# A change to a kernel

A Trainium2 kernel in raw Bass. Each change is traced through the code before it is run; then its result is given, and at the end why.

## The inputs

From the reference program:

~~~python
D_MODEL = 1024
BATCH = 1
SEQ = 512
DEPTH = 1
CHUNK = 64
N_META = 16
Q_BLOCK = 128
EPS = 1e-6
NEG_INF = -1e30
ROPE_BASE = 10000.0
FOX_HEADS = 8
FOX_HEAD_DIM = D_MODEL // (2 * FOX_HEADS)
FOX_WIDTH = FOX_HEADS * FOX_HEAD_DIM
MLA_HEADS = 8
MLA_NOPE_DIM = 64
MLA_ROPE_DIM = 32
MLA_V_DIM = D_MODEL // (2 * MLA_HEADS)
MLA_Q_RANK = D_MODEL // 4
MLA_KV_RANK = D_MODEL // 8
MLA_QK_DIM = MLA_NOPE_DIM + MLA_ROPE_DIM
MLA_WIDTH = MLA_HEADS * MLA_V_DIM
D_MIX = FOX_WIDTH + MLA_WIDTH
IN_SPLITS = (FOX_WIDTH, FOX_WIDTH, FOX_WIDTH, FOX_HEADS, FOX_WIDTH,
             MLA_Q_RANK, MLA_KV_RANK, MLA_ROPE_DIM, MLA_WIDTH)
D_IN = sum(IN_SPLITS)
CTX_LEN = 256
GRID_W = 64
D_MIX_2 = D_MODEL
HEAD_DIM = 64
ATT_HEADS = 8
ATT_KV_HEADS = 2
GQA_GROUP = ATT_HEADS // ATT_KV_HEADS
D_ATT = ATT_HEADS * HEAD_DIM
D_ATT_KV = ATT_KV_HEADS * HEAD_DIM
ATT_SCALE = HEAD_DIM ** -0.5
ROPE_THETA = 10000.0
ROPE_PAIRS = HEAD_DIM // 4
RWKV_HEADS = 8
RWKV_HEAD = 64
D_DECAY_LORA = 64
def setup_inputs(seed=0):
    out = dict(first_inputs(seed))
    for name, value in second_inputs(seed + 1).items():
        if name != "x":
            out[name + "_2"] = value
    return out
def setup_inputs(seed=0):
    import zlib
    import numpy as np
    out = dict(_drawn_inputs(seed))
    spreads = {}
    factors = {'q_norm': 4.3,
     'kv_norm': 2.828,
     'ctx_2': 4.161,
     'c_ctx_2': 3.316,
     'b_ada_2': 7.604,
     'q_gain_2': 8.0,
     'k_gain_2': 8.0,
     'decay_up_2': 8.0,
     'iclr_a0_2': 5.594,
     'iclr_up_2': 3.306,
     'k_k_2': 3.521,
     'k_a_2': 3.224,
     'lnx_g_2': 8.0,
     'lnx_b_2': 54.134,
     'ln1_b_2': 2.947,
     'ln2_b_2': 2.918}
    for name, (base, spread) in spreads.items():
        noise = np.random.default_rng([zlib.crc32(name.encode()), seed]).standard_normal(out[name].shape)
        drawn = base * np.exp(spread * noise) if base else spread * noise
        out[name] = __import__('jax').numpy.asarray(drawn.astype(out[name].dtype))
    for name, factor in factors.items():
        out[name] = (out[name] * factor).astype(out[name].dtype)
    return out
~~~

## The kernel

This version passes the check below. Parts that the changes do not touch are left out, as marked.

~~~python
from contextlib import ExitStack
import concourse.bass as bass
from concourse import mybir
F32 = mybir.dt.float32
U32 = mybir.dt.uint32
BF16 = mybir.dt.bfloat16
ALU = mybir.AluOpType
ACT = mybir.ActivationFunctionType
AX = mybir.AxisListType.X
P = 128
D = 1024
KT = D // P
# ... lines 13 to 19 left out
EXP, CAP = 16, 64
# ... lines 21 to 30 left out
for _name, _w in (("ident", 128), ("ident2", 64), ("causal", 128), ("mcos", 80), ("msin", 80),
# ... lines 32 to 45 left out
VEC = {}
# ... lines 47 to 52 left out
(LOAD, FIRST, PROJ1, FOX, MLAPREP, MLA, OUT1, MOD, PROJ2, QTURN, GQA, RWKV, RWPOST, OUT2, ROUTE, EXPERTS,
 FINAL) = range(17)
N_SCAN = 27
LIVES = [
    ("kept", KEPT, LOAD, FINAL), ("const", NCONST - KEPT, LOAD, RWPOST), ("vec", NVEC, LOAD, FINAL), ("small", 624, LOAD, FINAL),
# ... lines 58 to 70 left out
    ("mod", 96, LOAD, FINAL), ("csil", 16, LOAD, PROJ1), ("adarow", 4 * 512, LOAD, PROJ1), ("ctx", 2 * D, MLA, MOD), ("lnx", 6 * D, OUT1, MOD),
# ... lines 72 to 76 left out
    ("rT", 4 * SEQ, PROJ2, RWPOST), ("kT", 4 * TOK2, PROJ2, RWPOST), ("vT", 4 * TOK2, PROJ2, RWPOST),
    ("wal", TOK2, PROJ2, RWKV), ("gl", TOK2, PROJ2, RWPOST),
    ("mixT2", 4 * 512, GQA, OUT2),
    ("kkT", 4 * TOK2, PROJ2, RWKV), ("kksq", 4 * TOK2, PROJ2, PROJ2), ("kkn", TOK2, PROJ2, QTURN),
    ("lora", 2 * 512, GQA, RWKV), ("gateup", 512, GQA, RWPOST), ("scanc", NSCANC, GQA, RWKV),
    ("yacc", 4 * 512, RWKV, RWPOST), ("scan", N_SCAN * 512, RWKV, RWPOST), ("rwT", 4 * 512, RWKV, OUT2),
] + [
# ... lines 84 to 89 stand in the diff
    ("sg", 512 * 2, EXPERTS, EXPERTS), ("hidT", 2 * 512, EXPERTS, EXPERTS),
    ("ypair", 2 * D, EXPERTS, EXPERTS),
]
NHALF = 128 + 128 + 64
DMA_SCRATCH = 2048
MAXF = (229344 - DMA_SCRATCH - 128) // 4 - RING * SLOT - 64 - NHALF // 2
def place():
    def order(t):
        return t[0] != "xring", t[0] not in ("kept", "vec", "small", "mod"), first.index(t[0]) if t[0] in first else 99, -(t[3] - t[2]), -t[1]
# ... lines 99 to 147 left out
for _e in range(EXP + 1):
    EXP_ORDER += [("gu", _e, 0)] * (_e < EXP) + [("down", _e - 1, 0)] * (_e > 0) + [("gu", _e, 1)] * (_e < EXP)
# ... lines 150 to 159 left out
def unit_list(w):
    def cols(m, lo, n):
        return (m[:, lo:lo + n].rearrange("(k p) n -> p k n", p=P), m.shape[0] // P, n)
    def rows(m, half):
        return m.rearrange("(p k) n -> p k n", k=KT)[:, 4 * half:4 * half + 4, :], 4, D
# ... lines 165 to 177 left out
            units += [rows(w["exp_w_gate_2"][0, e], n), rows(w["exp_w_up_2"][0, e], n)]
        else:
            units += [rows(w["exp_w_down_2"][0, e], n) for n in range(2)]
    return units
STAGES = {
# ... lines 183 to 199 stand in the diff
        ("R1b", 0), ("an", 1), ("ab", 1), ("U0", 0), ("tX0", 1), ("Z1", 1), ("T", 0), ("x1", 1),
        ("rows", 1), ("U1", 0), ("Z2", 1), ("tX1", 1), ("dS1", 0), ("dS2", 0), ("x2", 1), ("lora", 2),
        ("Z3", 1), ("tX2", 1), ("y1", 0), ("x3", 1), ("ak", 1), ("tX3", 1), ("Z4", 1), ("y2", 0),
        ("vnT", 1), ("y3", 0), ("xt4", 1), ("R1a", 1),
    ),
# ... lines 205 to 219 left out
TILES = (1, 2, 0, 3)
# ... lines 221 to 245 left out
def program(nc, w, out):
    at, top = place()
    with ExitStack() as ctx:
# ... lines 249 to 252 left out
        PS = ctx.enter_context(nc.psum_tensor("PS", [P, 8 * BANK], F32))
# ... lines 254 to 256 left out
        def sem(name):
            if name not in sems:
                sems[name] = ctx.enter_context(nc.semaphore(name))
            return sems[name]
        def stage(name):
            return sem(next(k for k, v in STAGES.items() if name in v))
        def after(name):
            return stage(name), next(v.index(name) + 1 for v in STAGES.values() if name in v)
        def T(name, lo=0, n=None, p=(0, P)):
            off, size = at[name]
            assert lo + (size - lo if n is None else n) <= size, name
            return arena[p[0]:p[1], off + lo:off + (size if n is None else lo + n)]
# ... lines 269 to 279 left out
        def small(n):
            small_at[0] += n
            assert small_at[0] <= 624
            return T("small", small_at[0] - n, n)
        def bank(b, lo=0, n=BANK, p=(0, P)):
            return PS[p[0]:p[1], b * BANK + lo:b * BANK + lo + n]
        def bc(ap, n):
            return ap.unsqueeze(2).broadcast_to([ap.shape[0], ap.shape[1], n])
        def rep(ap, n):
            return ap.unsqueeze(1).broadcast_to([ap.shape[0], n, ap.shape[1]])
# ... lines 290 to 296 left out
        ln2 = ring[:, XSLOTS[(6 * EXP - 6) % XN], 0:2 * D]
# ... lines 298 to 303 left out
        bn_parts = small(12).rearrange("p (c n) -> p c n", n=6)
        bn_both = small(2)
        ln_var, ln_std, ln_rstd, ln_nb = (small(22) for _ in range(4))
        st_sum, st_nmean, st_ss, st_var, st_std, st_rstd, st_nb = (small(6) for _ in range(7))
        nbias, rsum, rinv = (small(32) for _ in range(3))
        gss, gstd, grs = small(44), small(44), small(44)
        mss, mstd, mrs = small(10), small(10), small(10)
        omsc = small(32)
        kah, kao = small(4), small(4)
# ... lines 313 to 318 stand in the diff
        phase_n = {}
        def phase_leave(e):
            e.drain()
            e.sem_inc(sem("phase_left"), 1)
            phase_n[e] = phase_n.get(e, 0) + 1
# ... lines 324 to 330 left out
            def link(ins):
                n[0] += 1
                ins.then_inc(sem(name), 1)
                e.wait_ge(sem(name), n[0])
                return ins
# ... lines 336 to 360 left out
        def _(sp):
            sp.dma_start(T("kept"), w["consts"][:, 0:KEPT]).then_inc(sem("ident_loaded"), 16)
            sp.dma_start(T("vec"), w["vecs"]).then_inc(sem("vec_loaded"), 16)
            xin = T("xin").rearrange("p (t d) -> p t d", d=D)
            sp.dma_start(xin[0:META, 4, :], w["meta"]).then_inc(sem("x_loaded4"), 16)
            sp.dma_start(xin[:, 0, :], w["x"][0, 0:P, :]).then_inc(sem("x_loaded0"), 16)
            for i, (src, k, n) in enumerate(units[:U_EXP]):
                if i == 1:
                    for t in range(1, 4):
                        sp.dma_start(xin[:, t, :], w["x"][0, t * P:(t + 1) * P, :]).then_inc(sem(f"x_loaded{t}"), 16)
                if i == RING:
                    sp.dma_start(T("const"), w["consts"][:, KEPT:NCONST]).then_inc(sem("const_loaded"), 16)
                if i >= RING:
                    sp.wait_ge(*last_read(i - RING))
                if i == UNIT_OF["cqkv"]:
                    sp.dma_start(unit(i)[:, :, 416:424], w["w_in"][0][:, 1536:1544].rearrange("(k p) n -> p k n", p=P))\
                        .then_inc(sem("flog_loaded"), 16)
                sp.dma_start(unit(i)[:, :, 0:416] if i == UNIT_OF["cqkv"] else unit(i), src).then_inc(loaded(i)[0], 16)
            for x, (src, _, _) in enumerate(units[U_EXP:]):
                slot = XSLOTS[x % XN]
                if x >= XN:
                    sp.wait_ge(*last_read(U_EXP + x - XN))
                elif slot == SCAN_SLOT:
                    for name, n in SCAN_TOTAL.items():
                        sp.wait_ge(sem(name), n)
                    sp.dma_start(T("x2"), x1_dram).then_inc(sem("x1_back"), 16)
# ... lines 387 to 392 stand in the diff
                elif slot < 8:
                    sp.wait_ge(sem("phase_left"), 4 * 7)
                elif slot == 8:
                    sp.wait_ge(sem("y_done"), 8)
                else:
                    for i, t in enumerate(TILES):
                        sp.wait_ge(sem("xn_ready"), i + 1)
                        sp.dma_start(xn_dram[t * P:(t + 1) * P, :], T("xn", t * D, D)).then_inc(sem("xn_saved"), 16)
                    sp.wait_ge(sem("phase_left"), 4 * 8)
                    sp.wait_ge(sem("rows_in"), 16)
                sp.dma_start(unit(U_EXP + x), src).then_inc(loaded(U_EXP + x)[0], 16)
            sp.wait_ge(sem("down_half"), EXP - 1)
            sp.dma_start(ln2, w["ln2"].broadcast_to([P, 2 * D])).then_inc(sem("ln2_loaded"), 16)
            for i, t in enumerate((0, 2, 1, 3)):
                sp.wait_ge(sem("out_ready"), i + 1)
                sp.dma_start(out[0, t * P:(t + 1) * P, :], T("x2").rearrange("p (t d) -> p t d", d=D)[:, t, :])\
                    .then_inc(sem("out_stored"), 16)
            sp.wait_ge(sem("out_stored"), 64)
        def tile_stats(dve, link, src, i, name):
            dve.bn_stats(bn_parts[:, 0, :], src[:, 0:512])
            link(dve.bn_stats(bn_parts[:, 1, :], src[:, 512:1024]))
            link(dve.bn_aggr(bn_both, bn_parts))
            dve.tensor_scalar(ln_var[:, i:i + 1], bn_both[:, 1:2], LN_EPS, None, ALU.add)\
                .then_inc(stage(f"{name}_var"), 1)
            dve.wait_ge(*after(f"{name}_std"))
            link(dve.reciprocal(ln_rstd[:, i:i + 1], ln_std[:, i:i + 1]))
            link(dve.scalar_tensor_tensor(out=ln_nb[:, i:i + 1], in0=bn_both[:, 0:1], scalar=-1.0,
                                          in1=ln_rstd[:, i:i + 1], op0=ALU.mult, op1=ALU.mult))
# ... lines 421 to 510 left out
        def att_act(act, kind):
            for i in range(PAIRS + 3):
                if i >= 3:
# ... lines 514 to 517 left out
                    act.activation(factor[:, G % 2, :], bank(7, P, P), ACT.Copy).then_inc(sem("factor_out"), 1)
                if i < PAIRS:
                    G, qt = BASE[kind] + i, i // 4
                    for r in range(2):
# ... lines 522 to 525 left out
                        act.activation(probs[kind][:, G % 2, r, 0:att_width(kind, qt)], att_scores(kind, qt, r), ACT.Exp,
                                       bias=nbias[:, m:m + 1], accum_out=rsum[:, m:m + 1])\
# ... lines 528 to 568 left out
        def att_pool(pool, kind, gate):
            for p in range(PAIRS):
# ... lines 571 to 575 left out
                if gate is None:
                    pool.tensor_copy(to, bc(rinv[:, 2 * p:2 * p + 2], 64)).then_inc(sem("scaled_ready"), 1)
                    continue
                pool.tensor_tensor(to,
                                   gate[:, p // 4, p % 4 * P:p % 4 * P + P].rearrange("p (r n) -> p r n", r=2),
                                   bc(rinv[:, 2 * p:2 * p + 2], 64), ALU.mult).then_inc(sem("scaled_ready"), 1)
# ... lines 582 to 688 left out
        def jobs_pe(pe, phase, before=None):
# ... lines 690 to 713 left out
        def job_empty(e, is_act, name, i, s):
# ... lines 715 to 725 left out
            if name == "fk":
                for q in range(2):
                    half = (q * 64, q * 64 + 64)
# ... lines 729 to 775 left out
            if name == "mk":
                for q in range(2):
                    half = (q * 64, q * 64 + 64)
                    copy(mkT[0:64, 2 * i + q, 0:264], bank(A, 0, 264, half))
                    ins = copy(mkT[0:64, 2 * i + q, 264:528], bank(B, 0, 264, half))
# ... lines 781 to 793 left out
        def jobs_empty(e, which, phase, after=None, behind=None):
            for n, (ph, name, i, eng) in enumerate(JOBS):
# ... lines 796 to 803 left out
                if name == "rw":
                    e.wait_ge(sem("slot_act"), emptied(n)[1])
                    e.sem_inc(sem("raw_ready"), 1)
# ... lines 807 to 810 left out
        ident = C("ident")
# ... lines 812 to 815 left out
        mod = T("mod").rearrange("p (c v) -> p c v", v=2)
        ctxr = T("ctx").rearrange("p (t d) -> p t d", d=D)
        lnx = T("lnx").rearrange("p (t d) -> p t d", d=D)
        def qn(t):
            return T("qrot", t * 512, 512) if t < 3 else T("gsq")
        mixT2 = T("mixT2").rearrange("p (k t) -> p k t", t=SEQ)
        rwT = T("rwT").rearrange("p (k t) -> p k t", t=SEQ)
        x2 = T("x2").rearrange("p (t d) -> p t d", d=D)
# ... lines 824 to 829 stand in the diff
        slot_first = T("picked", 40, 8)
        HALVES = (0, 64 + EXP)
        top_val = T("ln1", 1024, 64, HALVES)
        top_pos = T("ln1", 1088, 64, HALVES).bitcast(U32)
        top_tok = T("ln1", 1152, 64, HALVES)
        top_other = T("ln1", 1216, 64, HALVES)
# ... lines 836 to 854 left out
        def pcol(b, d, half=0):
            return (2 * b + d) * BANK + half * 256
        def pair(b, half=0):
            return PS[:, 2 * b * BANK:(2 * b + 2) * BANK].rearrange("p (d n) -> p d n", d=2)[:, :, half * 256:
                                                                                            half * 256 + 256]
        def pair4(b, half=0):
            return PS[:, 2 * b * BANK:(2 * b + 2) * BANK].rearrange("p (d s n) -> p d s n", d=2, n=64)[
                :, :, half * 4:half * 4 + 4, :]
# ... lines 863 to 869 left out
        def masks(name, i=0):
            return C(name, i * 256, 256).rearrange("p (s n) -> p s n", n=64).unsqueeze(1).broadcast_to([P, 2, 4, 64])
# ... lines 872 to 914 left out
        def rwkv_pe(pe, mixed):
# ... lines 916 to 935 left out
            def split(x, where, width=64, part=0):
                def block(d, j, q):
                    i, o = half_other(where, j, q)
                    lo = (4 * o + 2 * d + j // 2) * width + part * 64
                    return x[i * 64:i * 64 + 64, lo:lo + 64]
                return block
# ... lines 942 to 1013 left out
            for g in range(-2, 12):
# ... lines 1015 to 1044 left out
                if now == 11:
                    turn_y(0)
                    pe.wait_ge(*after("boosted0"))
# ... lines 1048 to 1058 left out
                if now == 11:
                    pe.wait_ge(*after("boosted1"))
# ... lines 1061 to 1065 left out
                    mm.then_inc(stage("gt1_rep"), 1)
# ... lines 1067 to 1125 left out
            pe.wait_ge(*after("gt1_ready"))
# ... lines 1127 to 1133 left out
            pe.wait_ge(*after("boosted3"))
# ... lines 1135 to 1142 left out
        def experts_pe(pe):
            def gather(p):
                pe.wait_ge(sem("rows_in"), 16 * (p + 1))
                for half in range(2):
                    if p >= 1:
                        pe.wait_ge(sem("xin_dve" if half else "xin_act"), p)
# ... lines 1149 to 1211 left out
            def last_scatter():
                pe.wait_ge(sem("hotT_ready"), EXP // 2)
                for t, n in ((2, 0), (2, 1), (3, 0)):
                    rows_to_sum(t, n)
                pe.wait_ge(sem("y_left"), EXP)
# ... lines 1217 to 1223 left out
            for e in range(EXP + 1):
# ... lines 1225 to 1228 left out
                if e == EXP:
                    pe.wait_ge(sem("added"), 8 * (EXP // 2 - 1))
# ... lines 1231 to 1252 left out
        def rwkv_dve(dve, link):
# ... lines 1254 to 1258 left out
                dve.tensor_tensor_scan(W["P"][:, 0:256], C("seg", 0, 256), W["sg"][:, 0:256], 0.0, ALU.mult, ALU.add)
                return dve.tensor_tensor_scan(W["P"][:, 256:512][:, ::-1], C("seg", 256, 256)[:, ::-1],
                                              W["sg"][:, 256:512][:, ::-1], 0.0, ALU.mult, ALU.add)
# ... lines 1262 to 1293 left out
            def boosted(i):
                dve.wait_ge(*after(f"bonus{i}"))
                dve.tensor_tensor(boost(i).rearrange("p j (c n) -> p j c n", n=64),
                                  bank(BONUS_BANK[i]).rearrange("p (j c n) -> p j c n", j=4, n=64),
                                  vT[:, :, 4 + 2 * TILES[i]:6 + 2 * TILES[i], :], ALU.mult).then_inc(stage(f"boosted{i}"), 1)
# ... lines 1299 to 1405 left out
        def _(pe):
# ... lines 1407 to 1446 left out
            def turn_normed(i, A):
# ... lines 1448 to 1450 left out
                mm.then_inc(sem("h_turned"), 1)
            for t in range(4):
                if t == 2:
                    pe.wait_ge(sem("hT_ready"), 2)
                    pe.wait_ge(sem("hT_act"), 2)
# ... lines 1456 to 1467 left out
            def needs_hT(name, i):
                if name == "gkv":
                    if i == 2:
                        turn_normed(5, 6)
                    pe.wait_ge(sem("hT_ready"), max(i + 1, 3 + i if i < 4 else 0))
                    pe.wait_ge(sem("hT_act"), max(i + 1, 3 + i if i < 4 else 0))
# ... lines 1474 to 1476 left out
            def turn_heads(t):
# ... lines 1478 to 1483 left out
                mm = pe.transpose(bank(b, 0, P), gkv[:, t, 0:P], ident)
                if t >= 2:
                    for j in range(4):
                        mm = pe.transpose(bank(2 + b, j * P, P), qn(t - 2)[:, j * P:j * P + P], ident)
# ... lines 1488 to 1506 left out
            phase_end(pe)
            def mixed(i, n, ks=range(KT)):
                t = TILES[i]
                for k in ks:
                    lhs = mixT2[:, k, t * P:t * P + P] if k < 4 else rwT[:, k - 4, t * P:t * P + P]
# ... lines 1512 to 1549 stand in the diff
                at = 64 * (t // 2)
                mm = pe.matmul(bank(2 * TILES[2], t % 2 * P, P, (at, at + EXP)), aff[:, t, :], ident, start=True, stop=True)
            mm.then_inc(stage("aff_turned"), 1)
            pe.wait_ge(*after("rank_ready"))
            for half, (tok, val) in enumerate(((top_tok, top_val), (top_tok, top_other))):
                rows = slice(64 * half, 64 * half + EXP)
                for q in range(2):
                    which = ident[rows, 64 * half + q:64 * half + EXP:2]
                    for what, lo in ((tok, 0), (val, 8)):
                        mm = pe.matmul(bank(1 + 2 * half, lo, 8, (64 * q, 64 * q + 64)), what[rows, :], which,
                                       start=True, stop=True)
            mm.then_inc(stage("rank_turned"), 1)
# ... lines 1562 to 1564 left out
        def _(act):
# ... lines 1566 to 1568 left out
            def xT_half(t, A):
                act.wait_ge(sem("x_turned"), t + 2)
                for k in range(4):
                    ins = act.activation(xT[:, k, META + t * P:META + t * P + P], bank(A, k * P, P), ACT.Copy,
                                         scale=T("vec", VEC["norm_pre"][0] + k, 1))
# ... lines 1574 to 1590 left out
            def log_of_forget(name, i):
                if (name, i) == ("fv", 1):
# ... lines 1593 to 1598 left out
                    act.sem_inc(stage("mss_ready"), 1)
# ... lines 1600 to 1608 left out
                link(act.activation(lz, lz, ACT.Exp, scale=-1.0))
                act.activation(lz, lz, ACT.Ln, bias=1.0).then_inc(stage("logf_ready"), 1)
# ... lines 1611 to 1626 left out
            def hT_half(i):
                act.wait_ge(sem("h_turned"), i + 1)
                v, A = (1, 6 - 2 * i) if i < 2 else (0, 2 * i - 4)
                for k in range(4):
                    ins = act.activation(hT[:, k, i * P:i * P + P], bank(A, k * P, P), ACT.Identity,
                                         scale=omsc[:, 8 * v + k:8 * v + k + 1], bias=mod[:, k, v:v + 1])
                ins.then_inc(sem("hT_act"), 1)
# ... lines 1634 to 1646 left out
            def last_hT(name, i):
# ... lines 1648 to 1650 left out
                if (name, i) == ("gq", 3):
                    act.wait_ge(sem("hT_ready"), 6)
# ... lines 1653 to 1658 left out
            for t in range(6):
                act.wait_ge(sem("qk_turned"), t + 1)
                b = t % 2
                half = t // 3 * 64
# ... lines 1663 to 1689 left out
            def affine(i):
                act.wait_ge(sem("rw_cols"), i + 1)
                for j in range(4):
                    ins = act.activation(of_tile(rwT, i)[:, j, :], bank(TURN_BANK[i], j * P, P), ACT.Identity,
                                         scale=T("vec", VEC["lnx_g"][0] + j, 1), bias=T("vec", VEC["lnx_b"][0] + j, 1))
# ... lines 1695 to 1697 left out
            for g in range(-2, 12):
# ... lines 1699 to 1724 left out
                if runs("U1e", now):
                    needs(act, ("U1", now))
                    signal(act.activation(both("U"), pair(1, 1), ACT.Copy), "U1e", now)
# ... lines 1728 to 1730 left out
                if runs("XT1", near):
                    needs(act, ("tX1", near), ("x1", near))
                    signal(act.activation(both("XT"), pair(3, 0), ACT.Copy), "XT1", near)
                if runs("XT2", near):
                    needs(act, ("tX2", near), ("x2", near))
                    signal(act.activation(both("XT"), pair(3, 0), ACT.Copy), "XT2", near)
                if now == 10:
                    squared(0)
                if runs("tsg", ahead):
                    needs(act, ("sga", ahead))
                    signal(act.activation(W["sg"], W["sg"], ACT.Tanh, scale=0.5), "tsg", ahead)
                if runs("ta", ahead):
                    needs(act, ("aa", ahead))
                    signal(act.activation(W["a"], W["a"], ACT.Tanh, scale=0.5), "ta", ahead)
                if runs("XT3", near):
                    needs(act, ("tX3", near), ("x3", near))
                    signal(act.activation(both("XT"), pair(3, 0), ACT.Copy), "XT3", near)
                if runs("Ei", ahead):
                    needs(act, ("scan", ahead), ("al", ahead - 1), ("rt", ahead - 1), ("wc", ahead - 1))
                    signal(act.activation(inner(Ei), W["P"].rearrange("p (s n) -> p s n", n=64), ACT.Exp, scale=-DECAY), "Ei", ahead)
                if now == 10:
                    squared(1)
                if runs("vn", near):
                    needs(act, ("vnT", near), ("R1a", near - 1), ("dS1", near - 1), ("y2", near - 1))
                    signal(act.activation(both("vN"), pair(3, 0), ACT.Copy), "vn", near)
# ... lines 1756 to 1760 left out
                if runs("Ev", ahead):
                    needs(act, ("scan", ahead), ("bt", ahead - 1), ("kd", ahead - 1))
                    signal(act.activation(W["Ev"], W["P"], ACT.Exp, scale=DECAY), "Ev", ahead)
                if runs("kf", ahead):
                    needs(act, ("ta", ahead), ("ak", ahead - 1), ("rows", ahead - 1))
                    for j in range(4):
                        ins = act.activation(both4("kd")[:, :, j, :], both4("a")[:, :, j, :], ACT.Identity, scale=kah[:, j:j + 1],
                                             bias=kao[:, j:j + 1])
# ... lines 1769 to 1771 left out
            act.wait_ge(*after("gt1_rep"))
            act.activation(T("grow"), PS[:, 6 * BANK:8 * BANK], ACT.Copy).then_inc(stage("gt1_ready"), 1)
            squared(2)
            squared(3)
            root_y(2)
            root_y(3)
# ... lines 1778 to 1800 stand in the diff
            def xin_half(p):
                act.wait_ge(sem("gathered"), 2 * p + 1)
                for k in range(4):
                    ins = act.activation(xinT[:, p % 2, k, :], bank(4, k * P, P), ACT.Identity,
                                         scale=omsc[:, 16 + k:17 + k], bias=mod[:, 24 + k, 0:1])
                ins.then_inc(sem("xin_act"), 1)
            xin_half(0)
            for e in range(EXP + 1):
                if e:
# ... lines 1810 to 1812 left out
                    act.activation(T("hidT", ((e - 1) % 2) * 512, 512), bank(2), ACT.Copy)\
                        .then_inc(sem("hidT_ready"), 1)
                if e % 2 and e < EXP - 1:
                    xin_half(e // 2 + 1)
                if e < EXP:
# ... lines 1818 to 1824 left out
            def row_sum(t):
                act.wait_ge(sem("scattered"), 4 * EXP - 8 + 2 * t + 2)
                act.activation(x2[:, t, :], summed(t), ACT.Copy, accum_out=ln_rstd[:, 18 + t:19 + t])\
                    .then_inc(stage(f"o{t}_sum"), 1)
            def row_squares(t):
                act.wait_ge(*after(f"o{t}_mean"))
                act.activation(x2[:, t, :], summed(t), ACT.Square, bias=ln_nb[:, 18 + t:19 + t],
# ... lines 1832 to 1841 left out
        def _(dve):
            link = chain(dve, "dve_chain")
            dve.memset(T("small"), 1.0).then_inc(stage("small_clear"), 1)
# ... lines 1845 to 1864 left out
            dve.tensor_tensor(xT[:, :, 0:META], bank(2, 0, P).rearrange("p (k t) -> p k t", t=META),
                              bc(T("vec", VEC["norm_pre"][0], 8), META), ALU.mult).then_inc(sem("xT_dve"), 1)
# ... lines 1867 to 1977 left out
            def hT_half(i):
                dve.wait_ge(sem("h_turned"), i + 1)
# ... lines 1980 to 1983 left out
                ins.then_inc(sem("hT_ready"), 1)
# ... lines 1985 to 2011 left out
            dve.wait_ge(sem("hT_act"), 6)
# ... lines 2013 to 2053 left out
            for i in range(14):
# ... lines 2055 to 2059 left out
                link(dve.scalar_tensor_tensor(out=nb[:, lo:770], in0=nb[:, lo:770], scalar=0.5,
                                              in1=r[:, lo + 1:771], op0=ALU.mult, op1=ALU.subtract))
# ... lines 2062 to 2108 left out
            normed_keys(3)
            phase_end(dve)
            ka = T("vec", VEC["k_a"][0], 4)
            dve.tensor_scalar(kah, ka, 0.5, None, ALU.mult)
            dve.tensor_scalar(kao, ka, -0.5, 1.0, ALU.mult, ALU.add).then_inc(sem("ka_ready"), 1)
            att_dve(dve, "gqa", mixT2)
# ... lines 2115 to 2158 stand in the diff
            dve.tensor_tensor(aff, aff, bc(rri, EXP), ALU.mult).then_inc(stage("aff_ready"), 1)
            dve.wait_ge(*after("aff_turned"))
            work = [T("ln1", b * 256, 256, HALVES) for b in range(2)]
            for lo in (0, 64):
                ins = dve.tensor_copy(work[0][lo:lo + EXP, :], bank(2 * TILES[2], 0, 256, (lo, lo + EXP)))
# ... lines 2164 to 2173 left out
            second = slice(64, 64 + EXP)
# ... lines 2175 to 2177 left out
            dve.tensor_copy(top_tok[second, :], top_val[second, :]).then_inc(stage("rank_ready"), 1)
            dve.wait_ge(*after("rank_turned"))
# ... lines 2180 to 2184 left out
            link(dve.tensor_tensor(slot_tok, slot_tok, rest[:, 0:8], ALU.subtract))
# ... lines 2186 to 2188 left out
            dve.sem_inc(sem("rows_named"), 1)
# ... lines 2190 to 2197 left out
            def xin_half(p):
                dve.wait_ge(sem("gathered"), 2 * p + 2)
                for k in range(4, 8):
                    ins = dve.tensor_scalar(xinT[:, p % 2, k, :], bank(5, (k - 4) * P, P), omsc[:, 16 + k:17 + k],
                                            mod[:, 24 + k, 0:1], ALU.mult, ALU.add)
# ... lines 2203 to 2214 left out
            def mean_out(t):
                c = slice(18 + t, 19 + t)
                dve.wait_ge(*after(f"o{t}_sum"))
                dve.tensor_scalar(ln_nb[:, c], ln_rstd[:, c], -1.0 / D, None, ALU.mult).then_inc(stage(f"o{t}_mean"), 1)
# ... lines 2219 to 2232 left out
            def stats_out(t):
                c = slice(18 + t, 19 + t)
                dve.wait_ge(sem("scattered"), 4 * EXP - 8 + 2 * t + 2)
# ... lines 2236 to 2238 left out
                dve.tensor_scalar(ln_var[:, c], bn_both[:, 1:2], LN_EPS, None, ALU.add).then_inc(stage(f"o{t}_var"), 1)
# ... lines 2240 to 2286 left out
        def _(pool):
# ... lines 2288 to 2292 left out
            pool.tensor_copy(unit_half, C("ident")).then_inc(sem("halves_made"), 1)
# ... lines 2294 to 2311 left out
            pool.dma_start(mqT[QK:QK + 4, :, :], rep(w["chunk_rows"][:, 0:SEQ], 8)).then_inc(sem("side_rows"), 16)
# ... lines 2313 to 2319 left out
            pool.dma_start(T("norm_post"), w["norm_post"].broadcast_to([P, D])).then_inc(sem("npost_loaded"), 16)
# ... lines 2321 to 2326 left out
            pool.wait_ge(sem("hT_ready"), 6)
            pool.wait_ge(sem("hT_act"), 6)
            pool.wait_ge(sem("x1_saved"), 64)
            pool.dma_start(T("gains"), w["gains"].broadcast_to([P, 128])).then_inc(sem("gains_loaded"), 16)
# ... lines 2331 to 2391 left out
                    for j in range(4):
                        pool.tensor_scalar(rk_prod(j), rT[:, j, :], T("vec", VEC["r_k"][0] + j, 1), None, ALU.mult)\
                            .then_inc(sem("pool_chain"), 1)
                        pool.wait_ge(sem("pool_chain"), j + 1)
                        pool.tensor_tensor(rk_prod(j), rk_prod(j), kT[:, j, CTX:TOK2], ALU.mult).then_inc(stage(f"rk{j}"), 1)
# ... lines 2397 to 2402 stand in the diff
            phase_end(pool)
            pool.wait_ge(sem("rows_named"), 1)
            pool.wait_ge(sem("xn_saved"), 64)
            for p in range(EXP // 2):
                if p:
# ... lines 2408 to 2410 left out
def constants():
# ... lines 2412 to 2415 left out
    c["ident"][:] = p == n128
# ... lines 2417 to 2436 left out
        before = (s < o) if d == 0 else (s > o)
# ... lines 2438 to 2509 left out
~~~

## The check

Each version is built for the chip and then run in the instruction-level simulator with its race detector on. The run must end, and the outputs must be finite and agree with the reference within bounds. A version can fail by a data race, a semaphore race, a deadlock, NaN or inf, wrong values, a read of memory that it has not written, or a refusal by the build. The simulator fills memory that was never written with NaN and refuses most reads of bytes that still belong to an earlier tile.

## Change 1, to the kernel above

~~~diff
--- before.py
+++ after.py
@@ -84,6 +84,8 @@
     ("x2", 4 * D, RWPOST, FINAL), ("ln1", 2 * D, RWPOST, ROUTE),
     ("grow", D, RWPOST, ROUTE), ("tokrow", 512, ROUTE, EXPERTS), ("grow2", D, OUT2, EXPERTS),
     ("xn", 4 * D, OUT2, ROUTE), ("h2T", 2 * D, OUT2, ROUTE), ("router", 128, RWPOST, ROUTE),
+    ("lncol", 8, RWPOST, ROUTE), ("folded", 3 * 128, OUT2, ROUTE), ("foldsum", 48, OUT2, ROUTE), ("lconst", 48, OUT2, ROUTE),
+    ("lbase", 64, OUT2, ROUTE),
     ("aff", 64, OUT2, ROUTE), ("picked", 48, ROUTE, EXPERTS),
     ("hotT", 2 * 512, EXPERTS, EXPERTS), ("xrows", D, EXPERTS, EXPERTS),
     ("xinT", 2 * KT * P, EXPERTS, EXPERTS), ("xring", 4 * SLOT, OUT2, EXPERTS), ("xlate", SLOT, ROUTE, EXPERTS), ("xlast", SLOT, EXPERTS, EXPERTS),
@@ -183,17 +185,17 @@
     "dve_stage": (
         "small_clear x4_var x0_var x1_var x2_var x3_var mvar_ready flog_ready cq_scaled hs0_var hs1_var ys0_var hs2_var ys1_var hs3_var "
         "ys2_var hs4_var ys3_var hs5_var gvar_ready kkn_ready "
-        "yc0 yc1 yvar0 yn0 yvar1 yn1 boosted0 boosted1 yc2 yc3 yvar2 yn2 yvar3 yn3 boosted2 boosted3 z0_var f0_var z1_var f1_var z2_var f2_var z3_var f3_var logits_in aff_ready rank_ready  "
+        "yc0 yc1 yvar0 yn0 yvar1 yn1 boosted0 boosted1 yc2 yc3 yvar2 yn2 yvar3 yn3 boosted2 boosted3 z0_var folds_summed f0_var z1_var f1_var z2_var f2_var z3_var f3_var logits_in aff_ready rank_ready  "
         "o0_var o1_mean o2_var o1_var o3_mean o3_var ").split(),
     "act_stage": (
         "x4_ss x4_std x0_ss x0_std x1_ss x1_std x2_ss x2_std x3_ss x3_std mss_ready mstd_ready logf_ready hs0_std hs1_std ys0_ss ys0_std hs2_std ys1_ss ys1_std "
         "hs3_std ys2_ss ys2_std hs4_std ys3_ss ys3_std hs5_std gstd_ready "
-        "ysq0 ysq1 ystd0 ystd1 gt1_ready ysq2 ysq3 ystd2 ystd3 z0_std f0_std z1_std f1_std z2_std f2_std z3_std f3_std aff_exp gt2_ready  "
+        "ysq0 ysq1 ystd0 ystd1 gt1_ready ysq2 ysq3 ystd2 ystd3 z0_std f0_std z1_std f1_std lconst_ready z2_std f2_std z3_std f3_std aff_exp gt2_ready  "
         "o1_sum o0_std o1_ss o3_sum o2_std o1_std o3_ss o3_std ").split(),
     "pool_stage": (
         "rk0 rk1 rk2 rk3 ").split(),
     "pe_stage": (
-        "bonus0 bonus1 gt1_rep bonus2 bonus3 gt2_rep aff_turned rank_turned ").split(),
+        "bonus0 bonus1 gt1_rep bonus2 bonus3 lconst_rep gt2_rep aff_turned rank_turned ").split(),
 }
 SCAN_STEP = {
     "pe": (
@@ -313,6 +315,7 @@
         wcs = (small(8), small(8))
         yst, yvar, ystd = small(32), small(32), small(32)
         rmx, rsm, rri = small(4), small(4), small(4)
+        lscale, unit_col = small(4), small(1)
         m8 = small(8)
         ada_sum = small(16).rearrange("p (b c) -> p b c", b=2)
         block = ctx.enter_context(nc.Block())
@@ -387,6 +390,7 @@
                     sp.dma_start(T("ln1"), w["ln1"].broadcast_to([P, 2 * D])).then_inc(sem("ln1_loaded"), 16)
                     sp.dma_start(T("router"), w["router_w_2"][0].rearrange("(p k) e -> p k e", k=KT))\
                         .then_inc(sem("ln1_loaded"), 16)
+                    sp.dma_start(T("lncol"), w["ln1"][0, D:2 * D].rearrange("(p k) -> p k", k=KT)).then_inc(sem("ln1_loaded"), 16)
                     sp.wait_ge(sem("phase_left"), 4 * 7)
                 elif slot < RING:
                     sp.wait_ge(*last_read(max(i for i in range(U_EXP) if i % RING == slot)))
@@ -824,6 +828,8 @@
         xn = T("xn").rearrange("p (t d) -> p t d", d=D)
         h2T = T("h2T").rearrange("p (b k t) -> p b k t", b=2, k=KT)
         router = T("router").rearrange("p (k e) -> p k e", e=EXP)
+        folded = T("folded").rearrange("p (w e k) -> p w e k", w=3, k=KT)
+        logit_bank = 2 * TILES[0]
         aff = T("aff").rearrange("p (t e) -> p t e", e=EXP)
         slot_tok, slot_gate = T("picked", 0, 8), T("picked", 8, 8)
         slot_row = T("picked", 16, 8).bitcast(U32)
@@ -1512,38 +1518,43 @@
                     mm = pe.matmul(bank(2 * t + n), lhs, unit(U_OUT2 + n)[:, k, :], start=(k == 0), stop=(k == KT - 1))
                 return mm
             rwkv_pe(pe, mixed)
-            def turn_xn(i):
+            def turn_u(i):
                 t = TILES[i]
-                pe.wait_ge(sem("xn_ready"), i + 1)
+                pe.wait_ge(sem("u_ready"), i + 1)
                 for k in range(KT):
                     mm = pe.transpose(bank(2 * t + k // 4, k % 4 * P, P), xn[:, t, k * P:k * P + P], ident)
-                mm.then_inc(sem("h_turned"), 1)
+                    if k % 4 == 3:
+                        mm.then_inc(sem("u_turned"), 1)
             def logits(i):
-                pe.wait_ge(sem("hT_ready"), 6 + i + 1)
-                pe.wait_ge(sem("hT_act"), 6 + i + 1)
-                if i == 0:
-                    pe.wait_ge(sem("ln1_loaded"), 32)
                 for k in range(KT):
-                    mm = pe.matmul(bank(2 * TILES[0], TILES[i] * EXP, EXP), h2T[:, i % 2, k, :], router[:, k, :],
+                    if k % 4 == 0:
+                        pe.wait_ge(sem("u_left"), 2 * i + k // 4 + 1)
+                    mm = pe.matmul(bank(logit_bank, TILES[i] * EXP, EXP), h2T[:, i % 2, k, :], folded[:, 0, :, k],
                                    start=(k == 0), stop=(k == KT - 1))
                 mm.then_inc(sem("logits_of"), 1)
-            turn_xn(0)
+            def folds():
+                pe.wait_ge(sem("u_left"), 2)
+                pe.wait_ge(*after("folds_summed"))
+                pe.matmul(bank(logit_bank, 4 * EXP, 48), unit_col.broadcast_to([P, P]), T("foldsum"), start=True, stop=True)\
+                    .then_inc(stage("lconst_rep"), 1)
+            turn_u(0)
             for n in range(2):
                 mm = mixed(2, n)
             mm.then_inc(sem("y_done"), 1)
-            turn_xn(1)
+            turn_u(1)
+            folds()
             logits(0)
             for n in range(2):
                 mm = mixed(3, n)
             mm.then_inc(sem("y_done"), 1)
-            turn_xn(2)
+            turn_u(2)
             logits(1)
             for c in range(8):
                 mm = pe.matmul(bank(2 * TILES[1] + c // 4, (c % 4) * P, P), mod[:, 40 + c, 0:1].broadcast_to([P, P]), ident,
                                start=True, stop=True)
             mm.then_inc(stage("gt2_rep"), 1)
             logits(2)
-            turn_xn(3)
+            turn_u(3)
             logits(3)
             pe.wait_ge(*after("aff_ready"))
             for t in range(4):
@@ -1778,23 +1789,35 @@
             affine(2)
             affine(3)
             phase_end(act)
-            def h2T_half(i):
-                act.wait_ge(sem("h_turned"), 6 + i + 1)
+            def u_out(i):
                 if i >= 2:
                     act.wait_ge(sem("logits_of"), i - 1)
-                for k in range(4):
-                    ins = act.activation(h2T[:, i % 2, k, :], bank(2 * TILES[i], k * P, P), ACT.Identity,
-                                         scale=omsc[:, 16 + k:17 + k], bias=mod[:, 24 + k, 0:1])
-                ins.then_inc(sem("hT_act"), 1)
+                for half in range(2):
+                    act.wait_ge(sem("u_turned"), 2 * i + half + 1)
+                    act.activation(h2T[:, i % 2, 4 * half:4 * half + 4, :], bank(2 * TILES[i] + half).rearrange("p (k t) -> p k t", k=4),
+                                   ACT.Copy).then_inc(sem("u_left"), 1)
+            def normed_rows(i):
+                t = TILES[i]
+                act.wait_ge(sem("f_ready"), i + 1)
+                act.wait_ge(sem("u_turned"), 2 * i + 2)
+                act.activation(xn[:, t, :].rearrange("p (k m) -> p m k", k=KT), x2[:, t, :].rearrange("p (m k) -> p m k", k=KT),
+                               ACT.Identity, scale=ln_rstd[:, 10 + i:11 + i], bias=ln_nb[:, 10 + i:11 + i])\
+                    .then_inc(sem("xn_ready"), 1)
             for t in range(4):
                 if t:
-                    h2T_half(t - 1)
+                    u_out(t - 1)
+                    normed_rows(t - 1)
+                if t == 2:
+                    act.wait_ge(*after("lconst_rep"))
+                    act.activation(T("lconst"), bank(logit_bank, 4 * EXP, 48), ACT.Copy).then_inc(stage("lconst_ready"), 1)
                 tile_root(act, 6 + t, f"z{t}")
+                if t == 3:
+                    u_out(3)
                 tile_root(act, 10 + t, f"f{t}")
-            h2T_half(3)
             act.dma_start(T("tokrow"), w["tokrow"].broadcast_to([P, SEQ])).then_inc(sem("late_rows_loaded"), 16)
             act.wait_ge(*after("logits_in"))
             act.activation(T("aff"), T("aff"), ACT.Exp).then_inc(stage("aff_exp"), 1)
+            normed_rows(3)
             act.wait_ge(*after("gt2_rep"))
             act.activation(T("grow2"), PS[:, 2 * TILES[1] * BANK:(2 * TILES[1] + 2) * BANK], ACT.Copy).then_inc(stage("gt2_ready"), 1)
             phase_end(act)
@@ -2115,44 +2138,58 @@
             phase_end(dve)
             rwkv_dve(dve, link)
             phase_end(dve)
-            def h2T_half(i):
-                dve.wait_ge(sem("h_turned"), 6 + i + 1)
-                if i >= 2:
-                    dve.wait_ge(sem("logits_of"), i - 1)
-                for k in range(4, KT):
-                    ins = dve.tensor_scalar(h2T[:, i % 2, k, :], bank(2 * TILES[i] + 1, (k - 4) * P, P), omsc[:, 16 + k:17 + k],
-                                            mod[:, 24 + k, 0:1], ALU.mult, ALU.add)
-                ins.then_inc(sem("hT_ready"), 1)
+            def logit_base(i):
+                base = T("lbase", 16 * i, 16)
+                link(dve.scalar_tensor_tensor(out=base, in0=T("lconst", 16, 16), scalar=ln_rstd[:, 10 + i:11 + i], in1=T("lconst", 32, 16),
+                                              op0=ALU.mult, op1=ALU.add))
+                link(dve.scalar_tensor_tensor(out=base, in0=T("lconst", 0, 16), scalar=ln_nb[:, 10 + i:11 + i], in1=base,
+                                              op0=ALU.mult, op1=ALU.add))
+            def logits_out(i):
+                dve.wait_ge(sem("logits_of"), i + 1)
+                link(dve.scalar_tensor_tensor(out=aff[:, TILES[i], :], in0=bank(logit_bank, TILES[i] * EXP, EXP),
+                                              scalar=lscale[:, i:i + 1], in1=T("lbase", 16 * i, 16), op0=ALU.mult, op1=ALU.add))
             dve.wait_ge(sem("x1_back"), 16)
             dve.wait_ge(*after("gt1_ready"))
-            dve.wait_ge(sem("ln1_loaded"), 32)
+            dve.wait_ge(sem("ln1_loaded"), 48)
             for i, t in enumerate(TILES):
                 x = x2[:, t, :]
                 dve.wait_ge(sem("y_done"), 4 + i + 1)
                 link(dve.tensor_tensor(xn[:, t, :], PS[:, t * 1024:t * 1024 + 1024], T("grow"), ALU.mult))
                 link(dve.scalar_tensor_tensor(out=x, in0=x, scalar=ALPHA, in1=xn[:, t, :], op0=ALU.mult, op1=ALU.add))
-                if i:
-                    h2T_half(i - 1)
+                if i == 3:
+                    dve.wait_ge(*after("lconst_ready"))
+                    for j in range(3):
+                        logit_base(j)
+                    logits_out(0)
                 c = slice(6 + i, 7 + i)
                 dve.bn_stats(bn_parts[:, 0, :], x[:, 0:512])
                 link(dve.bn_stats(bn_parts[:, 1, :], x[:, 512:1024]))
                 link(dve.bn_aggr(bn_both, bn_parts))
                 dve.tensor_scalar(ln_var[:, c], bn_both[:, 1:2], LN_EPS, None, ALU.add).then_inc(stage(f"z{i}_var"), 1)
-                link(dve.scalar_tensor_tensor(out=x, in0=x, scalar=bn_both[:, 0:1], in1=T("ln1", 0, D),
-                                              op0=ALU.subtract, op1=ALU.mult))
+                u = xn[:, t, :].rearrange("p (k m) -> p m k", k=KT)
+                dve.scalar_tensor_tensor(out=u, in0=x.rearrange("p (m k) -> p m k", k=KT), scalar=bn_both[:, 0:1],
+                                         in1=T("ln1", 0, D).rearrange("p (m k) -> p m k", k=KT),
+                                         op0=ALU.subtract, op1=ALU.mult).then_inc(sem("u_ready"), 1)
+                dve.wait_ge(sem("u_ready"), i + 1)
+                if i == 0:
+                    dve.wait_ge(sem("router_folded"), 3)
+                    dve.tensor_reduce(T("foldsum"), T("folded").rearrange("p (c k) -> p c k", k=KT), AX, ALU.add)\
+                        .then_inc(stage("folds_summed"), 1)
                 dve.wait_ge(*after(f"z{i}_std"))
                 link(dve.reciprocal(ln_rstd[:, c], ln_std[:, c]))
-                link(dve.scalar_tensor_tensor(out=x, in0=x, scalar=ln_rstd[:, c], in1=T("ln1", D, D),
+                link(dve.scalar_tensor_tensor(out=x.rearrange("p (m k) -> p m k", k=KT), in0=u, scalar=ln_rstd[:, c],
+                                              in1=T("ln1", D, D).rearrange("p (m k) -> p m k", k=KT),
                                               op0=ALU.mult, op1=ALU.add))
+                if i == 3:
+                    logits_out(1)
                 tile_stats(dve, link, x, 10 + i, f"f{i}")
-                dve.tensor_scalar(xn[:, t, :].rearrange("p (k m) -> p m k", k=KT), x.rearrange("p (m k) -> p m k", k=KT),
-                                  ln_rstd[:, 10 + i:11 + i], ln_nb[:, 10 + i:11 + i], ALU.mult, ALU.add)\
-                    .then_inc(sem("xn_ready"), 1)
-            h2T_half(3)
-            dve.wait_ge(sem("logits_of"), 4)
-            lg = bank(2 * TILES[0], 0, 64).rearrange("p (t e) -> p t e", e=EXP)
-            link(dve.tensor_reduce(rmx, lg, AX, ALU.max))
-            dve.tensor_tensor(aff, lg, bc(rmx, EXP), ALU.subtract).then_inc(stage("logits_in"), 1)
+                dve.sem_inc(sem("f_ready"), 1)
+                link(dve.tensor_tensor(lscale[:, i:i + 1], ln_rstd[:, c], ln_rstd[:, 10 + i:11 + i], ALU.mult))
+            logit_base(3)
+            logits_out(2)
+            logits_out(3)
+            link(dve.tensor_reduce(rmx, aff, AX, ALU.max))
+            dve.tensor_tensor(aff, aff, bc(rmx, EXP), ALU.subtract).then_inc(stage("logits_in"), 1)
             dve.wait_ge(*after("aff_exp"))
             link(dve.tensor_reduce(rsm, aff, AX, ALU.add))
             link(dve.reciprocal(rri, rsm))
@@ -2397,6 +2434,12 @@
             pool.wait_ge(sem("lora_loaded"), 48)
             pool.wait_ge(sem("gate_loaded"), 16)
             phase_end(pool)
+            pool.wait_ge(sem("ln1_loaded"), 48)
+            by_expert = router.rearrange("p k e -> p e k")
+            pool.tensor_tensor(folded[:, 0], by_expert, rep(omsc[:, 16:24], EXP), ALU.mult).then_inc(sem("router_folded"), 1)
+            pool.tensor_tensor(folded[:, 2], by_expert, rep(mod[:, 24:32, 0], EXP), ALU.mult).then_inc(sem("router_folded"), 1)
+            pool.wait_ge(sem("router_folded"), 2)
+            pool.tensor_tensor(folded[:, 1], folded[:, 0], rep(T("lncol"), EXP), ALU.mult).then_inc(sem("router_folded"), 1)
             for i, t in enumerate(TILES):
                 pool.wait_ge(sem("xn_ready"), i + 1)
                 pool.tensor_scalar(x2[:, t, :], x2[:, t, :], ALPHA, None, ALU.mult)
~~~

### Trace

1. Hunks in order.
- LIVES gains `lncol` 8, `folded` 384, `foldsum` 48, `lconst` 48 and `lbase` 64 words: 552 words, 2208 bytes per partition.
- STAGES gains `folds_summed` (DVE), `lconst_ready` (ACT) and `lconst_rep` (PE).
- `small` gains 4+4... precisely `lscale` (4) and `unit_col` (1).
- SP adds a third DMA on `ln1_loaded`.
- Names `folded` and `logit_bank` = 2*TILES[0] = 2 are added.
- PE: `turn_xn` becomes `turn_u`, `folds` is new, and `logits` reads `folded`.
- ACT: `u_out` copies both halves, `normed_rows` writes xn, and `lconst` is evacuated.
- DVE: u goes into xn, bases and logits are formed in SBUF, and `h2T_half` goes.
- Pool computes `folded`.

2. Correction to the `small` count: `small(4), small(1)` is 5 words. The visible calls before the change are 12+2+88+42+96+132+30+32+8 = 442, then 16+96+12+8+16 = 148, giving 590. With 5 more the sum is 595 against the assert at 624. Lines 290 to 303 are partly left out, so the total is not certain, but no printed line exceeds the limit. Placement of the 2208 bytes cannot be totalled from the printed lines.

3. Is `unit_col` ever written? `dve.memset(T("small"), 1.0)` fills it with 1.0 and nothing printed rewrites it. PE reads it after `folds_summed`, a later DVE increment. It is initialised and holds the right value.

4. Loads: three DMAs of 16 make 48, and DVE and Pool both wait for 48, the full total, so no partial count matters. PE lost its wait for 32. It no longer reads `router`; it reads `folded` after `folds_summed`, which DVE issues after `router_folded` 3. That order is complete.

5. Pool shapes: `by_expert` is [P,16,8] and `rep(omsc[:,16:24],16)` is [P,16,8]. `folded[:,1]` reads `folded[:,0]` after `wait_ge(router_folded, 2)`, which both earlier increments must meet. All operands are in SBUF, as GpSimd requires. Dim 0 is the partition dim throughout. DVE reduces [P,48,8] to 48 words, matching `foldsum`.

6. Algebra. u = (x - mean)·gamma and z = u·r1 + beta; the second norm is z·r2 + nb2. The logit is r1·r2·Σ(F0·u) + r2·Σ(F0·beta) + nb2·ΣF0 + Σ(router·shift). `lconst` columns 0, 16 and 32 hold ΣF0, ΣF0·beta and ΣF2. `logit_base` uses 16 with `ln_rstd[10+i]`, adds 32, then adds 0 with `ln_nb[10+i]`. `lscale` is r(6+i)·r(10+i). Every term is present with the right sign.
Layout: u is stored as column k*128+m for feature m*8+k. Its transpose puts m on partitions, and `router` and `lncol` use `(p k)`, so the indices agree.

7. DVE hazards on xn. xn[t] is first PS·grow (linked), then read by the linked x update. u then overwrites it with `u_ready`, followed by `wait_ge(u_ready, i+1)`. The z instruction reads u and is linked. `tile_stats` ends linked, so the sequencer's `sem_inc(f_ready)` follows completed work. This closes the concern that a bare increment fires early.

8. ACT `normed_rows(i)` waits for `f_ready` i+1 and `u_turned` 2i+2. DVE has read u and PE has transposed all eight blocks, so overwriting xn is ordered. It reads x2[t]; Pool's ALPHA scaling waits for `xn_ready` i+1, now incremented after that read. SP saves xn on the same count and in the same TILES order.

9. h2T slots. u_out(0) fills slot 0, u_out(1) slot 1. u_out(2) waits `logits_of` 1 before slot 0, and u_out(3) waits 2 before slot 1. `logits(i)` waits `u_left` 2i+1 and 2i+2: 1,2; 3,4; 5,6; 7,8. All counts fit two increments per tile.

10. PSUM bytes. turn_u(0) uses banks 2,3 after DVE has read them (`u_ready` 1). `folds` waits `u_left` 2 before writing bank 2 columns 64 to 111. Logits use columns 0 to 63. Later `start=True` matmuls clear bits, not data, so `lconst` and old logits survive, and no accumulation group is open across another. turn_u(1), (2), (3) use 4,5; 0,1; 6,7. gt2 reuses 4,5 after `u_left` 4. aff_turned reuses bank 0 after `aff_ready`.

11. Can bank 2 be touched by two engines at once? ACT's `lconst` read waits `lconst_rep`, while PE goes straight into logits(0) in the same bank. No semaphore orders that read against logits(0), or against logits(1). Likewise DVE's logits_out(0) is not ordered against logits(2). The bytes are disjoint, but PSUM by the Trainium skill collides by bank and quadrant.
In time, the ACT read comes after u_out(1) and the `f_ready` 2 wait, behind z and two bn_stats in DVE and a root in ACT. logits(0) is eight 16-column matmuls soon after turn_u(1). logits(1) waits for turn_u(2), which needs `u_ready` 3, behind two 1024-wide DVE operations, statistics and u. For logits_out(0), DVE first does two 1024-wide operations and six small ones, while logits(2) starts after one 512-wide ACT copy. Separation is likely at each place, though not guaranteed. This remains the open risk.

12. Deadlock walk. i=0: DVE waits `router_folded` 3 from Pool, which waits only for loads and its phase. ACT t=1 waits u_turned 1,2 from PE and f_ready 1. t=2: u_turned 3,4, then f_ready 2, then `lconst_rep`, which needs u_left 2 and folds_summed, both earlier. DVE i=3 waits `lconst_ready`, done before z2_std. logits_out(1) waits `logits_of` 2, which PE reaches after u_ready 3. ACT t=3: u_out(3) sits before f3 and waits u_turned 7,8. turn_u(3) needs u_ready 4, already given before z3_std, and logits(2) needs u_left 6, given at the top of t=3. `xn_ready` 4 follows aff_exp, which needs logits_in, reached after logits(3). No cycle.

13. Stage order. DVE issues z0_var, folds_summed, f0_var as listed. ACT issues f1_std, lconst_ready, z2_std as listed. PE issues bonus3, lconst_rep, gt2_rep. Counts agree with `after`.

14. Tail: rmx now reduces `aff`, each slice linked. The in-place subtract has the same access pattern, and `logits_in` precedes ACT's Exp.

15. Weighing: values, counts and byte-level ordering all hold. The riskiest new access is ACT's copy of bank 2 columns 64 to 111 beside PE's logits. Its data is closed by `act.wait_ge(*after("lconst_rep"))`, leaving only a same-bank overlap that timing likely avoids. Unseen space limits are the second risk. The forecast is a pass, with a bank conflict as the leading alternative.

Verdict before the run: it passes the check (chance of passing: 74 in 100).

### Result

The version failed with a data race.

~~~text
PsumBankConflict: PSUM bank conflict (core 0): Activation READ(PS) and the earlier PE WRITE(PS) both use PSUM bank 2, partitions 0-31, and nothing orders them: the earlier instruction is PE instruction #6493 and engine Activation is only synchronized with PE instructions through #6485.
Prior Instruction I-7922 :  PE Matmult out=[dt.float32@PS_set+1040:[[4096, 128], [1, 16]]] in=[dt.float32@arena_set+21661:[[40184, 128], [8, 16]], dt.float32@arena_set+10254:[[40184, 128], [1, 128]]] start_tensor_calc=False stop_tensor_calc=True tile_size=(128, 128) tile_position=(0, 0)  update:S[logits_of]++1
Current Instruction I-10832 : ACT Activation wait:S[pe_stage]>=6 out=[dt.float32@arena_set+22214:[[40184, 128], [1, 48]]] in=[dt.float32@PS_set+1088:[[4096, 128], [1, 48]], 0, 1, 0] func=ActivationFunctionType.Copy  update:S[act_stage]++1
~~~

## Trying a fix

Step 11 found it: ACT's `lconst` read, I-10832, knows PE through #6485, while `logits(0)`'s #6493 writes bank 2. Its DVE case, `logits_out(i)` beside later logits, is the same slip. Separate banks, plus a PE wait for `lconst_ready` before `logits(1)`, keep the early reads.

~~~diff
--- before.py
+++ after.py
@@ -830,5 +830,5 @@
         router = T("router").rearrange("p (k e) -> p k e", e=EXP)
         folded = T("folded").rearrange("p (w e k) -> p w e k", w=3, k=KT)
-        logit_bank = 2 * TILES[0]
+        logit_bank = (2 * TILES[0], 2 * TILES[0] + 1, 2 * TILES[2], 2 * TILES[3])
         aff = T("aff").rearrange("p (t e) -> p t e", e=EXP)
         slot_tok, slot_gate = T("picked", 0, 8), T("picked", 8, 8)
@@ -1527,8 +1527,10 @@
                         mm.then_inc(sem("u_turned"), 1)
             def logits(i):
+                if i == 1:
+                    pe.wait_ge(*after("lconst_ready"))
                 for k in range(KT):
                     if k % 4 == 0:
                         pe.wait_ge(sem("u_left"), 2 * i + k // 4 + 1)
-                    mm = pe.matmul(bank(logit_bank, TILES[i] * EXP, EXP), h2T[:, i % 2, k, :], folded[:, 0, :, k],
+                    mm = pe.matmul(bank(logit_bank[i], TILES[i] * EXP, EXP), h2T[:, i % 2, k, :], folded[:, 0, :, k],
                                    start=(k == 0), stop=(k == KT - 1))
                 mm.then_inc(sem("logits_of"), 1)
@@ -1536,5 +1538,5 @@
                 pe.wait_ge(sem("u_left"), 2)
                 pe.wait_ge(*after("folds_summed"))
-                pe.matmul(bank(logit_bank, 4 * EXP, 48), unit_col.broadcast_to([P, P]), T("foldsum"), start=True, stop=True)\
+                pe.matmul(bank(logit_bank[1], 4 * EXP, 48), unit_col.broadcast_to([P, P]), T("foldsum"), start=True, stop=True)\
                     .then_inc(stage("lconst_rep"), 1)
             turn_u(0)
@@ -1810,5 +1812,5 @@
                 if t == 2:
                     act.wait_ge(*after("lconst_rep"))
-                    act.activation(T("lconst"), bank(logit_bank, 4 * EXP, 48), ACT.Copy).then_inc(stage("lconst_ready"), 1)
+                    act.activation(T("lconst"), bank(logit_bank[1], 4 * EXP, 48), ACT.Copy).then_inc(stage("lconst_ready"), 1)
                 tile_root(act, 6 + t, f"z{t}")
                 if t == 3:
@@ -2147,5 +2149,5 @@
             def logits_out(i):
                 dve.wait_ge(sem("logits_of"), i + 1)
-                link(dve.scalar_tensor_tensor(out=aff[:, TILES[i], :], in0=bank(logit_bank, TILES[i] * EXP, EXP),
+                link(dve.scalar_tensor_tensor(out=aff[:, TILES[i], :], in0=bank(logit_bank[i], TILES[i] * EXP, EXP),
                                               scalar=lscale[:, i:i + 1], in1=T("lbase", 16 * i, 16), op0=ALU.mult, op1=ALU.add))
             dve.wait_ge(sem("x1_back"), 16)
~~~

Logits use banks 2, 3, 0 and 6, each after ACT's copy of it; `lconst` shares bank 3 only with `logits(1)`, which now waits for it. Banks 4 and 5 stay with gt2, and bank 0 is reused after `aff_ready`. The new wait needs `f_ready` 2, `u_turned` 4 and `lconst_rep`, all reached before `logits(1)`, so no cycle. A second fault in values or in left-out lines is the remaining risk; a pass is likelier. Chance of passing: 82 in 100.

The patched version passed the check.

The run confirms that the patched version passes; it was not run on a chip. The patch cures the fault: the logits keep four banks, and `logits(1)` waits for the one read it shares a bank with. "`lconst` shares bank 3 only with `logits(1)`" is false: `rank_turned` writes there too, after `rank_ready`. PE gives up starting `logits(1)` beside ACT's copy. Moving ACT's `lconst` copy, and with it the bases and every `logits_out`, behind `logits_of` 4 would also order the reads; that was not run. A bare wait for `logits_of` 4 where the early reads stand would deadlock, since `logits(2)` needs `u_out(2)`, which ACT issues after the copy, and `logits(3)` needs `u_ready` 4, which DVE gives after `logits_out(0)`. No hunk was tested alone.

## Why change 1 failed

The deciding rule is in the message and in the Trainium skill's page "PSUM — Partial Sum Buffer": two engines in one bank and quadrant must be ordered, whatever the columns. That page says an actual overlap on trn2 raises `PSUM_COLLISION` and mostly returns wrong data to readers, so a chip is exposed. Whether these two overlap in time there is not run. Before the change the logits shared bank 2 too, but DVE read only after `logits_of` 4.

The trace in hindsight. Step 11 found the exact pair: "No semaphore orders that read against logits(0)". It then discounted this with "Separation is likely at each place", and step 15 forecast a pass. That assumed the check looks for overlap in simulated time. The check text names a race detector and lists a data race as a failure, and the message faults the pair because "nothing orders them", so the missing edge decided the case. Step 15's "byte-level ordering all hold" applied the wrong unit, since the bank is what counts.

Step 11 was also incomplete on its second fault. It set `logits_out(0)` only against `logits(2)`. `logits_out(0)` waits for `logits_of` 1 and is equally unordered against `logits(1)`. `logits_out(1)` and `logits_out(2)` also read bank 2 with later logits matmuls unordered against them. The message reports only the ACT pair, so these were not shown failing by a run. The patched version has none of them: each tile's logits have their own bank, and the next writers of banks 0 and 3 come after `aff_ready` and `rank_ready`.

To carry over. When a change adds an ACT or DVE read of a PSUM bank while PE still has matmuls queued for the same 32-partition quadrants of that bank, look for a wait or a chain of waits that orders every one of them before or after the read. Disjoint columns and likely timing do not stand in for it.
